# A change to a kernel

A Trainium2 kernel in raw Bass. Each change is traced through the code before it is run; then its result is given, and at the end why.

## The inputs

From the reference program:

~~~python
D_MODEL = 1024
BATCH = 1
SEQ = 512
DEPTH = 2
N_MIXERS = 2
N_POOL_LAYERS = (DEPTH + N_MIXERS - 1) // N_MIXERS
N_MLA_LAYERS = DEPTH // N_MIXERS
EXPAND = 2
POOL_WIDTH = EXPAND * D_MODEL
POOL_WINDOWS = (2, 4, 8, 16)
N_POOL_GROUPS = len(POOL_WINDOWS)
POOL_GROUP = POOL_WIDTH // N_POOL_GROUPS
N_HEADS = 16
QK_NOPE_DIM = 128
QK_ROPE_DIM = 64
QK_HEAD_DIM = QK_NOPE_DIM + QK_ROPE_DIM
V_HEAD_DIM = 128
Q_LORA_RANK = 384
KV_LORA_RANK = 256
MLA_WIDTH = N_HEADS * V_HEAD_DIM
MLA_IN_WIDTH = Q_LORA_RANK + KV_LORA_RANK + QK_ROPE_DIM + MLA_WIDTH
ROPE_THETA = 10000.0
Q_BLOCK = 128
EPS = 1e-6
DEPTH_2 = 1
CHUNK = 64
SGU_CHUNK = 128
HEAD_DIM = 64
D_ATTN = D_MODEL // 2
N_ATTN_HEADS = D_ATTN // HEAD_DIM
D_SGU = D_MODEL // 2
SGU_GROUP_DIM = 64
N_SGU_GROUPS = D_SGU // SGU_GROUP_DIM
D_MIX = D_ATTN + D_SGU
D_IN = 3 * D_ATTN + N_ATTN_HEADS + 2 * D_SGU
D_FF = -(-8 * D_MODEL // (3 * 256)) * 256
_drawn_inputs = setup_inputs
def setup_inputs(seed=0):
    out = dict(first_inputs(seed))
    for name, value in second_inputs(seed + 1).items():
        if name != "x":
            out[name + "_2"] = value
    return out
def setup_inputs(seed=0):
    import zlib
    import numpy as np
    out = dict(_drawn_inputs(seed))
    spreads = {}
    factors = {'pool_norm': 3.101,
     'pool_scale': 4.881,
     'mla_norm': 8.0,
     'mla_q_norm': 8.0,
     'mla_kv_norm': 8.0,
     'sgu_ln_g_2': 5.489,
     'sgu_ln_b_2': 32.084}
    for name, (base, spread) in spreads.items():
        noise = np.random.default_rng([zlib.crc32(name.encode()), seed]).standard_normal(out[name].shape)
        drawn = base * np.exp(spread * noise) if base else spread * noise
        out[name] = __import__('jax').numpy.asarray(drawn.astype(out[name].dtype))
    for name, factor in factors.items():
        out[name] = (out[name] * factor).astype(out[name].dtype)
    return out
~~~

## The kernel

This version passes the check below. Parts that the changes do not touch are left out, as marked.

~~~python
from contextlib import ExitStack
import numpy as np
import concourse.bass as bass
from concourse import mybir
P = 128
S = 512
NB = S // P
D = 1024
DC = D // P
POOL_W = 2048
WINDOWS = (2, 4, 8, 16)
PAD = max(WINDOWS)
PC = POOL_W // P
PG = PC // len(WINDOWS)
POOL_ORDER = [PG * (len(WINDOWS) - 1 - n % len(WINDOWS)) + n // len(WINDOWS) for n in range(PC)]
HEADS, NOPE, ROPE, VD = 16, 128, 64, 128
HALF = ROPE // 2
QC, KC = 384 // P, 256 // P
LC = QC + KC
MLA_SCALE = float(NOPE + ROPE) ** -0.5
GH = P // HALF
GROUPS = HEADS // GH
FOX_HEADS, FOX_D = 8, 64
FOX_PAIRS = FOX_HEADS // 2
D_ATTN = FOX_HEADS * FOX_D
SGU_G, SGU_D = 8, 64
D_SGU = SGU_G * SGU_D
AC = D_ATTN // P
SC = D_SGU // P
SGU_HALF = 64
# ... lines 31 to 36 stand in the diff
COLUMN = [sum(S - P * c for c in range(b)) for b in range(NB + 1)]
SCORE_BANK = (0, 0, 1, 2)
SCORE_AT = (0, P, 0, 0)
# ... lines 40 to 42 left out
COLUMN_SIZES = (("pool_norm", DC), ("pool_scale", PC), ("mla_norm", DC), ("q_norm", QC), ("kv_norm", KC),
                ("final_norm", DC), ("mix_norm", DC), ("out_norm", DC), ("ffn_norm", DC),
# ... lines 45 to 52 stand in the diff
MIX = (("q", 0), ("k", 0), ("z", 0), ("z", 1), ("v", 0), ("v", 1), ("v", 2), ("v", 3), ("q", 1), ("k", 1),
       ("q", 2), ("k", 2), ("z", 2), ("z", 3), ("q", 3), ("k", 3), ("z", 4), ("z", 5), ("z", 6), ("z", 7))
MIXED = {unit: TILE["mix"] + i for i, unit in enumerate(MIX)}
QUARTER = D_SGU // 2
GATED = QUARTER + FOX_HEADS
WIDE = 4 * GATED
WIDE_TILES = (MIXED["z", 0], MIXED["z", 1])
# ... lines 60 to 64 left out
RING = 4
RAW = 2
HALF_D = D // 2
AHEAD = RING - 1
GROUP_TILES = ((("k", 0), ("rope", 0), ("rope", 1)), (("k", 1), ("q", 0), ("q", 1)), (("k", 2), ("q", 2)),
               (("k", 3), ("q", 3)), tuple(("v", b) for b in range(NB)))
UNITS = [(kind, g, j) for g in range(GROUPS) for tile in GROUP_TILES for kind, j in tile]
# ... lines 72 to 83 stand in the diff
    turn_1, turns = max(1, -(-first // RING)), (n - tail) // RING
    done = min(turn_1 * RING, n)
    for unit in range(first, done):
        yield 0, unit
    if turns > turn_1 + 1:
        with engine.Fori(turn_1, turns) as turn:
            for j in range(RING):
                yield turn, j
        done = turns * RING
    for unit in range(done, n):
        yield 0, unit
def starts(turn, j, n):
    return isinstance(turn, int) and j < n
class NormSemaphores:
    def __init__(self, sem, stage, before, chunks, common):
        self.before, self.chunks = before, chunks
        self.mean, self.prepared, self.inv, self.xg_hi, self.xg_lo = common
        self.x_ready = sem(f"{stage}_x_ready") if stage != "pool" else None
        self.squared = sem(f"{stage}_squared")
        self.summed = sem(f"{stage}_summed")
class HeadSemaphores:
    def __init__(self, sem, kind):
        self.scores = sem(f"{kind}_scores")
        self.peaks = sem(f"{kind}_peaks")
        self.exped = sem(f"{kind}_exped")
        self.transposed = sem(f"{kind}_transposed")
        self.prob_t_hi = sem(f"{kind}_prob_t_hi")
# ... lines 111 to 117 stand in the diff
    X = mybir.AxisListType.X
    ctx = ExitStack()
    with ctx:
        def sem(name):
            return ctx.enter_context(nc.semaphore(name))
        def sb(name, shape, dtype=f32):
            return ctx.enter_context(nc.sbuf_tensor(name, shape, dtype))
        def place(kib, name, shape, dtype=f32):
            with ExitStack() as s:
                if kib:
                    s.enter_context(nc.sbuf_tensor(f"below_{name}", [P, int(kib * 256)], f32))
                return s.enter_context(nc.sbuf_tensor(name, shape, dtype))
        def plain(ap):
            return ap.bitcast(f32)
# ... lines 132 to 141 left out
        ones = sb("ones", [P, P])
        inv = sb("inv", [P, S])
# ... lines 144 to 146 left out
        inv_sum = sb("inv_sum", [P, 2, NB])
# ... lines 148 to 165 left out
        y_hi = place(48, "y_hi", [P, PC, S], f32r)
        y_lo = place(16, "y_lo", [P, PC, S], f32r)
# ... lines 168 to 170 left out
        cos, sin = place(153, "cos", [P, S]), place(155, "sin", [P, S])
        lat = place(126, "lat", [P, LC, S])
        mla_xg_hi, mla_xg_lo = (place(80 + 16 * i, f"mla_xg_{i}", [P, DC, S], f32r) for i in range(2))
# ... lines 174 to 176 left out
        lat_sq, lat_sqsum = place(112, "lat_sq", [P, LC, S]), place(122, "lat_sqsum", [P, 2, S])
        v_hi, v_lo = (place(76 + 8 * i, f"v_{i}", [P, NB, S], f32r) for i in range(2))
# ... lines 179 to 188 stand in the diff
        fv_hi, fv_lo = (place(48 + 8 * i, f"fv_{i}", [P, NB, D_ATTN], f32r) for i in range(2))
        c_parts = place(64, "c_parts", [FOX_HEADS, 4, S], f32r)
# ... lines 191 to 215 left out
        bank = [ctx.enter_context(nc.psum_tensor(f"bank{b}", [P, S], f32)) for b in range(8)]
        MEAN_BANK = 7
        def col(name, k=0):
            at = COLUMNS[name] + k
            return cols[:, at:at + 1]
        tile_loaded = [sem(f"tile_loaded_{i}") for i in range(RAW)]
        tile_hi, tile_lo, tile_used = sem("tile_hi"), sem("tile_lo"), sem("tile_used")
# ... lines 223 to 226 left out
        norm = {n: NormSemaphores(sem, n, before, DC * i, common)
# ... lines 228 to 235 left out
        y_hi_done, y_lo_done = sem("y_hi_done"), sem("y_lo_done")
        chunk_done = sem("chunk_done")
        pos_in, angle_ready, table_done = sem("pos_in"), sem("angle_ready"), sem("table_done")
        mla_evac, lat_squared, lat_summed = sem("mla_evac"), sem("lat_squared"), sem("lat_summed")
        lat_mean, lat_prepared, lat_inv = sem("lat_mean"), sem("lat_prepared"), sem("lat_inv")
        lat_ready, lat_hi_done, lat_lo_done = sem("lat_ready"), sem("lat_hi_done"), sem("lat_lo_done")
        rope_k_summed = sem("rope_k_summed")
# ... lines 243 to 250 stand in the diff
        inv_t_sum, inv_t_ready = sem("inv_t_sum"), sem("inv_t_ready")
        v_summed, fv_hi_done, fv_lo_done = sem("v_summed"), sem("fv_hi_done"), sem("fv_lo_done")
# ... lines 253 to 274 left out
        def wait_unit(engine, u):
            if ends_tile(u):
# ... lines 277 to 282 stand in the diff
            b, half = divmod(i, 2)
# ... lines 284 to 288 left out
        def _(sp):
            sp.dma_start(raw[:, 0, 0:D], stream[0]).then_inc(tile_loaded[0], 16)
            for i in range(4):
                sp.dma_start(x[:, 2 * i:2 * i + 2, :], x_in[:, 2 * i:2 * i + 2, :]).then_inc(x_loaded[i], 16)
            sp.dma_start(raw[:, 1, 0:D], stream[1]).then_inc(tile_loaded[1], 16)
            def load(turn, j):
                if not starts(turn, j, RAW):
                    sp.wait_ge(tile_lo, turn * RING + (j - RAW + 1))
                    if isinstance(turn, int) and j in WIDE_TILES:
                        sp.dma_start(raw[:, j % RAW, :], stream_wide[j - WIDE_TILES[0]]).then_inc(tile_loaded[j % RAW], 16)
                    else:
                        sp.dma_start(raw[:, j % RAW, 0:D], stream[turn * RING + j]).then_inc(tile_loaded[j % RAW], 16)
            def rope_rows(g, part, halves):
                if part == 0:
                    sp.wait_ge(turned_hi_done, 2 * g + 2)
                else:
                    sp.wait_ge(turned_lo_done, 2 * g + 2)
                for i in halves:
                    source, at = (turned_hi, turned_lo)[part], HALF * (2 * part + i)
# ... lines 308 to 321 stand in the diff
                if h == 0:
                    sp.wait_ge(c_ready, 1)
                    sp.wait_ge(stacked_ones, 1)
                if h >= 2:
                    sp.wait_ge(fox.scores, 3 * (h - 1))
                for at, which, source in ((0, 0, fq_hi), (FOX_D, 0, fq_lo), (0, 1, fq_hi), (0, 2, fk_hi), (FOX_D, 2, fk_hi),
                                          (0, 3, fk_lo)):
# ... lines 329 to 335 stand in the diff
                load(0, TILE["mix"] + i)
                for h in heads_after.get(i, ()):
                    stack_head(h)
            sp.wait_ge(fox.scores, 3 * FOX_HEADS)
            sp.dma_start(x[:], spill).then_inc(x_back, 16)
# ... lines 341 to 344 left out
            sp.wait_ge(stored, 16 * 2 * NB)
        @block.gpsimd
        def _(pool):
# ... lines 348 to 357 left out
            def low_tiles(n, first=0):
                for turn, j in sweep(pool, n, first=first):
                    pool.wait_ge(tile_hi, turn * RING + (j + 1))
# ... lines 361 to 371 stand in the diff
            for step, blocks in enumerate(((0, 1), (2, 3), (0, 1, 2, 3))):
                for b in blocks:
                    if step < 2:
# ... lines 375 to 379 left out
                        pool.tensor_tensor(zv[:, b, :], zv[:, b, :], ln_b[:], ALU.add).then_inc(zvn_ready, 1)
# ... lines 381 to 384 left out
                    low_tiles(TILE["mix"] + i + 1, first=TILE["mix"] + i)
            low_tiles(N_TILES, first=TILE["mix"] + 24)
        @block.scalar
        def _(act):
            own = [0]
            def settle(instruction):
                own[0] += 1
                instruction.then_inc(asteps, 1)
                act.wait_ge(asteps, own[0])
            def split_tile(stage, turn, j):
                t = TILE[stage] + j + AHEAD
                if isinstance(turn, int) and t >= N_TILES:
                    return
                act.wait_ge(tile_loaded[t % RAW], turn * (16 * RING // RAW) + 16 * (t // RAW + 1))
                if not starts(turn, t, RING):
                    act.wait_ge(tile_used, turn * RING + (t - RING + 1))
                width = WIDE if isinstance(turn, int) and t in WIDE_TILES else D
                act.activation(w_hi[:, t % RING, 0:width], raw[:, t % RAW, 0:width], ACT.Copy).then_inc(tile_hi, 1)
# ... lines 403 to 414 left out
            split_tile("pool_u", 0, -3)
# ... lines 416 to 420 left out
            split_tile("pool_u", 0, -2)
# ... lines 422 to 426 left out
                    split_tile("pool_u", 0, -1)
            for n in range(PC):
                split_tile("pool_u", 0, n)
# ... lines 430 to 435 left out
                split_tile("pool_z", 0, n)
# ... lines 437 to 459 left out
                split_tile("pool_group", 0, n)
# ... lines 461 to 465 left out
            out_stage("pool_out", lambda k: norm_in_chunk(norm["mla"], k, mla_xg_hi, mla_sq, mla_sqsum, lambda c: col("mla_norm", c)))
            def unit_high(u):
# ... lines 468 to 473 stand in the diff
            def prepare_tile(g, i):
# ... lines 475 to 481 stand in the diff
            def prepare(g, j):
                for i in (j,) if j < GH - 1 else (j, GH):
                    prepare_tile(g, i)
            def turn_split(g):
                act.wait_ge(turned, 2 * g + 2)
                if g:
                    act.wait_ge(rope_q_in, 256 * g)
# ... lines 489 to 500 stand in the diff
                if u == LC + 1:
# ... lines 502 to 505 left out
                    act.activation(rope_k_hi[:], bank[5][:], ACT.Copy).then_inc(rope_k_hi_done, 1)
                if u == LC + 3:
                    for i in range(LC):
                        act.wait_ge(lat_ready, i + 1)
                        act.activation(lat_hi[:, i, :], lat[:, i, :], ACT.Copy).then_inc(lat_hi_done, 1)
                if u > LC + 1:
                    n = u - LC - 2
                    act.wait_ge(mla_evac, LC + 1 + n + 1)
# ... lines 514 to 521 stand in the diff
                    if b == 0 and h:
                        act.wait_ge(s.transposed, NB * h)
# ... lines 524 to 527 left out
            def normalise_last(h, target, before=0):
                b = NB - 1
                act.wait_ge(sum_inverted, before + h + 1)
                act.activation(target[:, ROW[b]:ROW[b + 1]], target[:, ROW[b]:ROW[b + 1]], ACT.Copy,
                               scale=inv_sum[:, h % 2, b:b + 1]).then_inc(probs, 1)
            def transposed_high(s, h, target, blocks=range(NB)):
                if h:
                    act.wait_ge(s.weighted, h)
                for b in blocks:
                    act.wait_ge(s.transposed, NB * h + b + 1)
                    act.activation(target[:, COLUMN[b]:COLUMN[b + 1]], bank[3 + b % 2][:, 0:S - P * b],
                                   ACT.Copy).then_inc(s.prob_t_hi, 1)
# ... lines 540 to 544 left out
            for h in range(HEADS):
                g, j = h // GH + 1, h % GH
                transposed_high(mla, h, prob_t_hi)
                if h + 1 < HEADS:
# ... lines 549 to 560 stand in the diff
            for k in range(14, PC):
                y_high(k, PC)
            n = norm["mix"]
            def mix_norm_chunk(k):
                act.wait_ge(n.x_ready, k + 1)
                act.activation(mix_xg_hi[:, k, :], x[:, k, :], ACT.Copy, scale=gain12[:, k:k + 1]).then_inc(n.xg_hi, 1)
# ... lines 567 to 577 left out
                split_tile("mix", 0, i - AHEAD)
# ... lines 579 to 687 left out
            def act_high(turn, n):
                index = turn * 2 + n
# ... lines 690 to 724 left out
        def _(dve):
            own = [0]
            def settle(instruction):
                own[0] += 1
                instruction.then_inc(steps, 1)
                dve.wait_ge(steps, own[0])
# ... lines 731 to 734 left out
            def sum_chunk(n, k, pairs):
                if k:
# ... lines 737 to 739 left out
                    for total, square in pairs:
                        dve.tensor_tensor(total, total, square(k), ALU.add).then_inc(n.summed, 1)
# ... lines 742 to 744 left out
            def norm_mean(n, b, source_scale=1.0 / D):
                dve.wait_ge(n.mean, n.before + 1)
                settle(dve.tensor_scalar(mean_sq[:], b[:], source_scale, EPS, ALU.mult, ALU.add))
# ... lines 748 to 754 stand in the diff
                    if k < DC:
                        take_bank(stage, n, k)
                    if k:
                        norm_chunk(n, k - 1, xg_hi, xg_lo, gain, [(sqsum[:], lambda c: sq[:, c % 2, :])])
# ... lines 759 to 798 left out
                dve.wait_ge(tile_used, TILE["pool_u"] + c + 1)
# ... lines 800 to 814 left out
                dve.wait_ge(tile_used, TILE["pool_z"] + c + 1)
# ... lines 816 to 824 left out
                    dve.wait_ge(tile_used, TILE["pool_group"] + c // 2 + 1)
# ... lines 826 to 836 left out
            def unit_low(u):
                kind, g, j = u
                hi, lo = {"k": (k_hi, k_lo), "q": (q_hi, q_lo), "v": (v_hi, v_lo)}[kind]
                dve.wait_ge(unit_hi, hi_units(u))
                dve.tensor_tensor(lo[:, j, :], bank[UNIT_BANK[UNIT[u]]][:], plain(hi[:, j, :]), ALU.subtract).then_inc(unit_evac, 1)
            def turn_half(g, j):
                u = ("rope", g, j)
                source = bank[UNIT_BANK[UNIT[u]]][:]
                wait_unit(dve, u)
                if j == 0:
                    if g:
                        dve.wait_ge(turned_lo_done, 2 * g)
                        dve.wait_ge(turned_hi_done, 2 * g)
                    settle(dve.tensor_tensor(turned_1[:], source, cos[:], ALU.mult))
                    dve.tensor_tensor(turned_2[:], source, sin[:], ALU.mult).then_inc(unit_evac, 1)
                else:
                    settle(dve.tensor_tensor(rope_t[:], source, sin[:], ALU.mult))
# ... lines 854 to 860 stand in the diff
                    dve.wait_ge(turned_hi_done, 2 * g + i + 1)
                    dve.tensor_tensor(turned_lo[:, i, :], t[:], plain(turned_hi[:, i, :]), ALU.subtract).then_inc(turned_lo_done, 1)
            def prepare_tile(g, i):
                for kind, k in GROUP_TILES[i]:
                    if kind == "rope":
# ... lines 866 to 872 stand in the diff
                source = bank[u % 4][:]
                if u < LC:
                    dve.tensor_tensor(lat[:, u, :], source, inv[:], ALU.mult).then_inc(mla_evac, 1)
                elif u == LC:
                    dve.wait_ge(table_done, 2)
                    dve.tensor_tensor(rope_a[0:ROPE, :], bank[u % 4][0:ROPE, :], cos[0:ROPE, :], ALU.mult)
                    dve.scalar_tensor_tensor(rope_a[ROPE:P, :], bank[u % 4][ROPE:P, :], col("rope_sign")[ROPE:P, :],
                                             sin[ROPE:P, :], ALU.mult, ALU.mult).then_inc(mla_evac, 1)
                    dve.wait_ge(mla_evac, LC + 1)
                    dve.tensor_tensor(rope_a[:], rope_a[:], inv[:], ALU.mult).then_inc(rope_k_ready, 1)
# ... lines 883 to 911 left out
            def peaks(s, h, scale, banks):
                for i in banks:
                    blocks = ((0, 1), (2,), (3,))[i]
                    dve.wait_ge(s.scores, 3 * h + i + 1)
                    if h >= 2:
                        dve.wait_ge(s.exped, NB * (h - 1))
                    for b in blocks:
                        target = bank[i][:, SCORE_AT[b]:SCORE_AT[b] + P * (b + 1)]
                        t = dve.tensor_tensor_reduce(out=target, in0=target, in1=mask[:, S - P * (b + 1):], scale=-scale, scalar=LARGEST,
                                                     op0=ALU.add, op1=ALU.min, accum_out=neg_peak[:, h % 2, b:b + 1])
                    t.then_inc(s.peaks, 1)
            def normalise(s, h, prob, before=0):
                dve.wait_ge(s.exped, NB * (h + 1))
                dve.reciprocal(inv_sum[:, h % 2, :], row_sum[:, h % 2, :]).then_inc(sum_inverted, 1)
                dve.wait_ge(sum_inverted, before + h + 1)
# ... lines 927 to 929 left out
            def transposed_low(s, h, hi, lo, blocks):
                for b in blocks:
                    dve.wait_ge(s.prob_t_hi, NB * h + b + 1)
# ... lines 933 to 938 stand in the diff
                prepare_tile(0, j)
            peaks(mla, 0, MLA_SCALE, (0, 1, 2))
            normalise(mla, 0, prob)
            prepare_tile(0, GH)
            for h in range(HEADS):
# ... lines 944 to 961 stand in the diff
            for k in range(DC + 1):
                if k < DC:
                    take_bank("mla_out", n, k)
                if k:
                    norm_chunk(n, k - 1, mix_xg_hi, mix_xg_lo, lambda c: gain12[:, c:c + 1], pairs)
            dve.wait_ge(n.mean, n.before + 1)
            settle(dve.tensor_scalar(mean_sq[:], bank[6][:], 1.0 / D, EPS, ALU.mult, ALU.add))
            dve.reciprocal(mean_sq[:], mean_sq[:]).then_inc(n.prepared, 1)
            dve.wait_ge(n.inv, n.before + 1)
            dve.wait_ge(n.mean, n.before + 2)
# ... lines 972 to 1031 left out
            def gate_groups(groups):
                dve.wait_ge(z_gelu, 2)
                for g in groups:
                    dve.wait_ge(sgu_mixed, g // 2 * 2 + 2)
                    mine = zu[:, :, SGU_D * g:SGU_D * (g + 1)]
                    at = NB * SGU_D * (g % 2)
# ... lines 1038 to 1130 left out
            def act_low(turn, n):
                index = turn * 2 + n
# ... lines 1133 to 1167 left out
        def _(pe):
            def three(target, a_hi, a_lo, b_hi, b_lo, start, stop):
                pe.matmul(target, a_hi, b_hi, start=start, stop=False)
                pe.matmul(target, a_hi, b_lo, start=False, stop=False)
                return pe.matmul(target, a_lo, b_hi, start=False, stop=stop)
            def wblock(t, i, width=P):
                return w_hi[:, t % RING, width * i:width * (i + 1)], w_lo[:, t % RING, width * i:width * (i + 1)]
            def wait_tile(turn, t):
                pe.wait_ge(tile_lo, turn * RING + (t + 1))
            def projection(stage, turn, j, b, xg_hi, xg_lo, first=None):
                t = TILE[stage] + j
                wait_tile(turn, t)
                for k in range(DC):
                    if first is not None:
                        pe.wait_ge(first.xg_lo, first.chunks + k + 1)
                    last = three(b[:], *wblock(t, k), xg_hi[:, k, :], xg_lo[:, k, :], k == 0, k == DC - 1)
                last.then_inc(tile_used, 1)
# ... lines 1185 to 1200 stand in the diff
                    pe.wait_ge(in_evac, turn * RING + (j - 3))
                projection("pool_u", turn, j, bank[j % 4], pool_xg_hi, pool_xg_lo, n if starts(turn, j, 1) else None)
# ... lines 1203 to 1205 left out
            for turn, j in sweep(pe, PC):
                pe.wait_ge(in_evac, turn * RING + (PC + j - 3))
                projection("pool_z", turn, j, bank[j % 4], pool_xg_hi, pool_xg_lo)
            for i in range(PC * PG // 8):
# ... lines 1210 to 1213 left out
                for half in range(2):
# ... lines 1215 to 1219 left out
                    for k in range(PG):
                        last = three(bank[c % 4][:], *wblock(t, PG * half + k), pooled_hi[:, PG * group + k, :],
                                     pooled_lo[:, PG * group + k, :], k == 0, k == PG - 1)
                    last.then_inc(tile_used if half else half_tile, 1)
            out_product("pool_out", 0)
            def unit(u):
# ... lines 1226 to 1235 stand in the diff
                if kind == "v":
                    for c in range(KC):
                        hi, lo = wblock(t, c, S)
                        a = slice(P * j, P * (j + 1))
                        last = three(b[:], lat_hi[:, QC + c, a], lat_lo[:, QC + c, a], hi, lo, c == 0, c == KC - 1)
                else:
                    first, chunks, base = QC if kind == "k" else 0, CHUNKS_OF[kind], unit_place(kind, j)[1]
                    for c in range(chunks):
                        last = three(b[:], *wblock(t, base + c), lat_hi[:, first + c, :], lat_lo[:, first + c, :],
                                     c == 0, c == chunks - 1)
                last.then_inc(tile_used if ends_tile(u) else unit_done, 1)
            def prepare_tile(g, i):
                for kind, k in GROUP_TILES[i]:
# ... lines 1249 to 1255 stand in the diff
                    pe.wait_ge(mla_evac, u - 3)
                if u == EARLY:
                    pe.wait_ge(lat_lo_done, LC)
# ... lines 1259 to 1263 left out
                if u == LC + 1:
                    pe.wait_ge(rope_k_ready, 1)
                    pe.matmul(bank[5][:], fold[:], rope_a[:], start=True, stop=True).then_inc(rope_k_summed, 1)
                    for i in range(2):
# ... lines 1268 to 1274 stand in the diff
                    i, at, n = SCORE_BANK[b], SCORE_AT[b], P * (b + 1)
                    if h and b != 1:
                        pe.wait_ge(mla.exped, NB * (h - 1) + (2, 3, 4)[i])
                    target = bank[i][:, at:at + n]
                    a = slice(P * b, P * (b + 1))
                    three(target, q_hi[:, j, a], q_lo[:, j, a], k_hi[:, j, 0:n], k_lo[:, j, 0:n], True, False)
                    pe.matmul(target, rope_q[:, g % 2, j, a], rope_k_hi[:, 0:n], start=False, stop=False)
                    last = pe.matmul(target, rope_q[:, g % 2, j, a], rope_k_lo[:, 0:n], start=False, stop=True)
                    if b:
                        last.then_inc(mla.scores, 1)
# ... lines 1285 to 1293 left out
            def weigh_mla(h):
# ... lines 1295 to 1301 stand in the diff
                    r = slice(COLUMN[b], COLUMN[b + 1])
                    last = three(bank[5][:, P * b:S], v_hi[:, b, a], v_lo[:, b, a], prob_t_hi[:, r], prob_t_lo[:, r],
                                 b == 0, b == NB - 1)
                last.then_inc(mla.weighted, 1)
# ... lines 1306 to 1325 stand in the diff
            def sgu_tile(i, blocks=range(NB)):
                t = MIXED["z", i]
                wait_tile(0, t)
                for b in blocks:
# ... lines 1330 to 1334 left out
                    at = QUARTER * (b % 2)
# ... lines 1336 to 1380 left out
            def sgu_mix(groups):
                for g in groups:
# ... lines 1383 to 1388 left out
                    at = NB * SGU_D * (g % 2)
                    three(bank[SGU_BANK[g // 2]][:, at:at + NB * SGU_D].rearrange("p (b d) -> p b d", b=NB), ws_hi[:, w],
                          ws_lo[:, w], zvn_hi[:, :, c], zvn_lo[:, :, c], True, True).then_inc(sgu_mixed, 1)
            def scores_fox(h, banks):
                slot, tail = stacked[:, h % 2], FOX_D + 4
                pe.wait_ge(head_stacked[h % 2], 8 * 16 * (h // 2 + 1))
                for i in banks:
                    blocks = ((0, 1), (2,), (3,))[i]
# ... lines 1397 to 1540 left out
def kernel(x, positions, pool_norm, pool_w_in, pool_w_group, pool_scale, pool_w_out, mla_norm, mla_w_in,
# ... lines 1542 to 1554 left out
    stream = np.zeros((N_TILES, P, 8 * P), np.float32)
# ... lines 1556 to 1559 left out
    def outputs(tile, w, at=0):
        for k in range(w.shape[0] // P):
            put(tile, at + P * k, rows(w, k))
# ... lines 1563 to 1568 left out
    for name, w in (("pool_out", pool_w_out), ("mla_out", mla_w_out)):
        chunks = w.shape[0] // P
# ... lines 1571 to 1575 left out
    for n in range(LC):
        outputs(t + n, mla_w_in[:, P * n:P * (n + 1)])
    half_1 = mla_w_in[:, LC * P:LC * P + HALF]
    half_2 = mla_w_in[:, LC * P + HALF:LC * P + ROPE]
# ... lines 1580 to 1586 stand in the diff
        group = slice(GH * g, GH * (g + 1))
        for tile in GROUP_TILES[:GH]:
            for kind, j in tile:
# ... lines 1590 to 1599 left out
        for i, kind in enumerate(("q", "k")):
# ... lines 1601 to 1603 left out
    stream_wide = np.zeros((len(WIDE_TILES), P, WIDE), np.float32)
    for c in range(4):
        at = gates + FOX_HEADS + (D_SGU if c < 2 else 0) + QUARTER * (c % 2)
        for k in range(DC):
            part = rows(w_in, k)[:, at:at + QUARTER]
# ... lines 1609 to 1626 left out
    columns = np.concatenate([as_columns(v) for v in (
        pool_norm, pool_scale, mla_norm, mla_q_norm, mla_kv_norm, final_norm, mix_norm, out_norm, ffn_norm,
        b_s, np.tile(inv_freq, GH), sign)], axis=1)
    counts = np.tile((1.0 / np.arange(1, PAD + 1)).astype(np.float32), (P, 1))
    lines = np.tile(np.concatenate([b_f, ln_g, ln_b, final_norm_2]), (P, 1))
    arrays = {
# ... lines 1633 to 1639 left out
        "stream_wide": stream_wide,
    }
    arrays = {k: np.ascontiguousarray(v) for k, v in arrays.items()}
# ... lines 1643 to 1649 stand in the diff
~~~

## The check

Each version is built for the chip and then run in the instruction-level simulator with its race detector on. The run must end, and the outputs must be finite and agree with the reference within bounds. A version can fail by a data race, a semaphore race, a deadlock, NaN or inf, wrong values, a read of memory that it has not written, or a refusal by the build. The simulator fills memory that was never written with NaN and refuses most reads of bytes that still belong to an earlier tile. The race detector takes semaphore waits and drains, with what follows from them, as order. Queue order serves between TensorE's matmuls and transposes, except in the row-tile case below; on another engine it does not order a compute instruction's write after an earlier compute instruction's read, whatever the distance. It also counts as data races, when nothing orders them, two engines on one PSUM bank and 32-partition quadrant, reads included; two matmuls from different row tiles of one tiling mode into one bank and quadrant; and two Pool instructions in which different Q7 cores both read or both write the same 16 partitions, the cores being counted from each operand's start partition. A wait on an engine's compute instruction covers its earlier compute instructions. Most reads of SBUF or PSUM bytes last written under another tensor's name are refused, padding included.

## Change 1, to the kernel above

~~~diff
--- before.py
+++ after.py
@@ -31,6 +31,7 @@
 FF = 2816
 FC = FF // P
 EPS = 1e-6
+ZN = PC - 3
 MASKED = -1e30
 LARGEST = 3e38
 ROW = [P * b * (b + 1) // 2 for b in range(NB + 1)]
@@ -45,8 +46,8 @@
                 ("b_s", SGU_G), ("inv_freq", 1), ("rope_sign", 1))
 COLUMNS = {name: sum(n for _, n in COLUMN_SIZES[:i]) for i, (name, _) in enumerate(COLUMN_SIZES)}
 N_COLUMNS = sum(n for _, n in COLUMN_SIZES)
-TILE_SIZES = (("pool_u", PC), ("pool_z", PC), ("pool_group", PC * PG // 8), ("pool_out", PC), ("mla_in", LC + 1 + PC + 1),
-              ("heads", 5 * GROUPS - 1), ("mla_out", PC), ("mix", 20),
+TILE_SIZES = (("pool_u", PC), ("pool_z", PC), ("pool_group", PC * PG // 8), ("pool_out", PC), ("mla_in", LC + 1 + ZN + 1),
+              ("heads", 5 * GROUPS - 1), ("mla_late", PC - ZN), ("mla_out", PC), ("mix", 20),
               ("mix_out", DC), ("ffn_up", 2 * FC), ("ffn_down", FC))
 TILE = {name: sum(n for _, n in TILE_SIZES[:i]) for i, (name, _) in enumerate(TILE_SIZES)}
 N_TILES = sum(n for _, n in TILE_SIZES)
@@ -72,12 +73,15 @@
 UNIT = {u: i for i, u in enumerate(UNITS)}
 UNIT_BANK = [(4 + i) % 8 for i in range(10)] + [6, 7, 5, 6] + [6 + i % 2 for i in range(14, len(UNITS))]
 CHUNKS_OF = {"k": KC, "q": QC, "rope": QC}
+ZX_PARTS = ((108, 3), (143, 3), (72, 1), (64, 1))
+OUT_BANK = {"pool_out": 4, "mla_out": 7}
+ZX_AT = [(i, c) for i, (_, n) in enumerate(ZX_PARTS) for c in range(n)]
 def unit_place(kind, j):
     for i, tile in enumerate(GROUP_TILES):
         if (kind, j) in tile:
             before = tile[:tile.index((kind, j))]
             return i, 0 if kind == "v" else sum(CHUNKS_OF[k] for k, _ in before)
-EARLY = LC + 1 + PC - 3
+EARLY = LC + 1 + ZN - 3
 def group_tile(g, i):
     return TILE["mla_in"] + EARLY if (g, i) == (0, 0) else TILE["heads"] - 1 + len(GROUP_TILES) * g + i
 def sweep(engine, n, tail=0, first=0):
@@ -111,7 +115,7 @@
         self.prob_t_lo = sem(f"{kind}_prob_t_lo")
         self.weighted = sem(f"{kind}_weighted")
         self.out = sem(f"{kind}_out")
-def build(nc, x_in, stream, columns, counts_in, positions, rows_in, w_s, stream_wide, spill, out):
+def build(nc, x_in, stream, columns, counts_in, positions, rows_in, w_s, stream_wide, spill, xg_spill, out):
     f32, f32r, i32 = mybir.dt.float32, mybir.dt.float32r, mybir.dt.int32
     ACT = mybir.ActivationFunctionType
     ALU = mybir.AluOpType
@@ -179,10 +183,11 @@
         k_hi, k_lo = (place(8 * i, f"k_{i}", [P, GH, S], f32r) for i in range(2))
         q_hi, q_lo = (place(92 + 8 * i, f"q_{i}", [P, GH, S], f32r) for i in range(2))
         rope_q = place(112, "rope_q", [P, 2, GH, S], f32r)
+        zx = [place(at, f"zx_{i}", [P, n, 2, S], f32r) for i, (at, n) in enumerate(ZX_PARTS)]
         prob = place(128, "prob", [P, ROW[NB]])
         prob_t_hi, prob_t_lo = (place(133 + 5 * i, f"prob_t_{i}", [P, COLUMN[NB]], f32r) for i in range(2))
         turned_1, turned_2 = place(72, "turned_1", [P, S]), place(74, "turned_2", [P, S])
-        rope_t = place(143, "rope_t", [P, S])
+        rope_t, rope_2 = place(143, "rope_t", [P, S]), place(108, "rope_2", [P, S])
         turned_hi, turned_lo = (place(145 + 4 * i, f"turned_hl_{i}", [P, 2, S], f32r) for i in range(2))
         fq_hi, fq_lo = (place(16 + 8 * i, f"fq_{i}", [P, FOX_PAIRS, S], f32r) for i in range(2))
         fk_hi, fk_lo = (place(32 + 8 * i, f"fk_{i}", [P, FOX_PAIRS, S], f32r) for i in range(2))
@@ -243,8 +248,10 @@
         rope_k_ready, rope_k_hi_done, rope_k_lo_done = sem("rope_k_ready"), sem("rope_k_hi_done"), sem("rope_k_lo_done")
         mz_silu = sem("mz_silu")
         x_spilled, x_back = sem("x_spilled"), sem("x_back")
+        zx_spilled, zx_back = sem("zx_spilled"), sem("zx_back")
         unit_done, unit_hi, unit_evac = sem("unit_done"), sem("unit_hi"), sem("unit_evac")
         turned, turned_hi_done, turned_lo_done, rope_q_in = sem("turned"), sem("turned_hi_done"), sem("turned_lo_done"), sem("rope_q_in")
+        rope_copied, turn_steps, y_last_done = sem("rope_copied"), sem("turn_steps"), sem("y_last_done")
         mla, fox = HeadSemaphores(sem, "mla_head"), HeadSemaphores(sem, "fox_head")
         probs, sum_inverted = sem("head_probs"), sem("sum_inverted")
         qk_ready, qk_hi, qk_lo = sem("qk_ready"), sem("qk_hi"), sem("qk_lo")
@@ -277,6 +284,10 @@
                 engine.wait_ge(tile_used, unit_tile(u) + 1)
             else:
                 engine.wait_ge(unit_done, sum(not ends_tile(o) for o in UNITS[:UNIT[u] + 1]))
+        def by_scalar(u):
+            return u[0] == "rope" and u[1] > 0 and u[2] == 1
+        def evacuated(u):
+            return sum(not by_scalar(o) for o in UNITS[:UNIT[u] + 1])
         def hi_units(u):
             return sum(o[0] != "rope" for o in UNITS[:UNIT[u] + 1])
         def store(engine, i):
@@ -308,14 +319,25 @@
                     for h in range(GH):
                         sp.dma_start(plain(rope_q[at:at + HALF, g % 2, h, :]),
                                      plain(source[HALF * h:HALF * h + HALF, i, :])).then_inc(rope_q_in, 16)
+            def reload(i):
+                first, n = ZX_AT.index((i, 0)), ZX_PARTS[i][1]
+                sp.dma_start(plain(zx[i][:]), xg_spill[:, first:first + n, :, :]).then_inc(zx_back, 16)
             for turn, j in sweep(sp, TILE["heads"]):
                 load(turn, j)
-            for i in range(5 * GROUPS):
+            for i in range(5 * GROUPS + 1):
                 load(0, TILE["heads"] + i)
                 if i < 4:
                     rope_rows(0, i // 2, (i % 2,))
-                elif i >= 8 and (i - 3) % 5 < 2:
-                    rope_rows((i - 3) // 5, (i - 3) % 5, (0, 1))
+                elif i >= 9 and (i - 4) % 5 < 2:
+                    rope_rows((i - 4) // 5, (i - 4) % 5, (0, 1))
+            sp.wait_ge(mla.scores, 3 * 12)
+            sp.wait_ge(zx_spilled, 32)
+            sp.wait_ge(rope_q_in, 256 * GROUPS)
+            for i in range(3):
+                reload(i)
+            load(0, TILE["heads"] + 5 * GROUPS + 1)
+            sp.wait_ge(tile_used, group_tile(GROUPS - 1, GH) + 1)
+            reload(3)
             def stack_head(h):
                 pair, rows, slot = h // 2, slice(FOX_D * (h % 2), FOX_D * (h % 2 + 1)), plain(stacked[:, h % 2])
                 sp.wait_ge(qk_lo, 2 * pair + 2)
@@ -329,7 +351,7 @@
                     sp.dma_start(slot[at:at + FOX_D, which, :], plain(source[rows, pair, :])).then_inc(head_stacked[h % 2], 16)
                 for at, which, part in ((FOX_D, 1, 0), (FOX_D + 2, 3, 2)):
                     sp.dma_start(slot[at:at + 2, which, :], plain(c_parts[h:h + 1, part:part + 2, :])).then_inc(head_stacked[h % 2], 16)
-            for turn, j in sweep(sp, TILE["mix"], first=TILE["heads"] + 5 * GROUPS):
+            for turn, j in sweep(sp, TILE["mix"], first=TILE["heads"] + 5 * GROUPS + 2):
                 load(turn, j)
             heads_after = {11: (0, 1), 13: (2, 3), 17: (4, 5), 19: (6,), 21: (7,)}
             for i in range(26):
@@ -361,11 +383,31 @@
                     width = WIDE if isinstance(turn, int) and j in WIDE_TILES else D
                     pool.tensor_tensor(w_lo[:, j % RING, 0:width], raw[:, j % RAW, 0:width], plain(w_hi[:, j % RING, 0:width]),
                                        ALU.subtract).then_inc(tile_lo, 1)
-            low_tiles(TILE["mla_out"] + RING)
-            for k in range(PC):
-                pool.wait_ge(y_hi_done, PC + k + 1)
-                pool.tensor_tensor(y_lo[:, k, :], z[:, k, :], plain(y_hi[:, k, :]), ALU.subtract).then_inc(y_lo_done, 1)
-            first = TILE["mla_out"] + RING
+            def turn_rows(g):
+                pool.wait_ge(unit_evac, evacuated(("rope", g, 0)))
+                pool.wait_ge(rope_copied, g)
+                for i, (t, table, op) in enumerate(((turned_1, sin, ALU.subtract), (turned_2, cos, ALU.add))):
+                    pool.tensor_tensor(rope_t[:], rope_2[:], table[:], ALU.mult).then_inc(turn_steps, 1)
+                    pool.wait_ge(turn_steps, 2 * g - 1 + i)
+                    pool.tensor_tensor(t[:], t[:], rope_t[:], op).then_inc(turned, 1)
+                    pool.wait_ge(turned, 2 * g + i + 1)
+                for i, t in enumerate((turned_1, turned_2)):
+                    pool.wait_ge(turned_hi_done, 2 * g + i + 1)
+                    pool.tensor_tensor(turned_lo[:, i, :], t[:], plain(turned_hi[:, i, :]), ALU.subtract).then_inc(turned_lo_done, 1)
+            first = 0
+            for g in range(1, GROUPS):
+                low_tiles(group_tile(g, 0) + AHEAD + 1, first=first)
+                first = group_tile(g, 0) + AHEAD + 1
+                turn_rows(g)
+            low_tiles(TILE["mla_out"] + 1, first=first)
+            first = TILE["mla_out"] + 1
+            for n, chunks in enumerate((range(0, 4), range(4, 6), range(6, 10), ())):
+                if n:
+                    low_tiles(first + 1, first=first)
+                    first += 1
+                for k in chunks:
+                    pool.wait_ge(y_hi_done, PC + k + 1)
+                    pool.tensor_tensor(y_lo[:, k, :], z[:, k, :], plain(y_hi[:, k, :]), ALU.subtract).then_inc(y_lo_done, 1)
             low_tiles(TILE["mix"], first=first)
             for i in range(20):
                 low_tiles(TILE["mix"] + i + 1, first=TILE["mix"] + i)
@@ -468,6 +510,7 @@
                 kind, g, j = u
                 if u == ("k", 0, 0):
                     act.wait_ge(x_spilled, 16)
+                    act.wait_ge(zx_spilled, 32)
                 target = {"k": k_hi, "q": q_hi, "v": v_hi}[kind]
                 wait_unit(act, u)
                 act.activation(target[:, j, :], bank[UNIT_BANK[UNIT[u]]][:], ACT.Copy).then_inc(unit_hi, 1)
@@ -475,7 +518,14 @@
                 for n, (kind, k) in enumerate(GROUP_TILES[i]):
                     if kind != "rope":
                         unit_high((kind, g, k))
-                    if n == 0:
+                    elif by_scalar((kind, g, k)):
+                        wait_unit(act, (kind, g, k))
+                        if g > 1:
+                            act.wait_ge(turned, 2 * g)
+                        act.activation(rope_2[:], bank[UNIT_BANK[UNIT[(kind, g, k)]]][:], ACT.Copy).then_inc(rope_copied, 1)
+                    if g and i == 1 and n == 0:
+                        turn_split(g)
+                    if n == (1 if g and i == 1 else 0):
                         t = group_tile(g, i)
                         stage = "mla_in" if t < TILE["heads"] else "heads"
                         split_tile(stage, 0, t - TILE[stage])
@@ -489,12 +539,16 @@
                 for i, t in enumerate((turned_1, turned_2)):
                     act.activation(turned_hi[:, i, :], t[:], ACT.Copy).then_inc(turned_hi_done, 1)
             act.dma_start(spill, x[:]).then_inc(x_spilled, 16)
-            for u in range(LC + 1 + PC):
+            for u in range(LC + 1 + ZN):
                 if u == EARLY:
                     prepare_tile(0, 0)
                 split_tile("mla_in", 0, u + int(u >= EARLY))
                 if u == 0:
                     norm_root(norm["mla"])
+                if u == 1:
+                    act.wait_ge(norm["mla"].xg_lo, norm["mla"].chunks + DC)
+                    for i, part in enumerate((mla_xg_hi, mla_xg_lo)):
+                        act.dma_start(xg_spill[:, :, i, :], plain(part[:])).then_inc(zx_spilled, 16)
                 if 1 <= u <= LC:
                     act.wait_ge(mla_evac, u)
                     act.activation(lat_sq[:, u - 1, :], lat[:, u - 1, :], ACT.Square).then_inc(lat_squared, 1)
@@ -514,8 +568,8 @@
                     act.activation(z[:, n, :], z[:, n, :], ACT.Silu).then_inc(mz_silu, 1)
                 if u == EARLY:
                     turn_split(0)
-            act.wait_ge(mla_evac, LC + 1 + PC)
-            act.activation(z[:, PC - 1, :], z[:, PC - 1, :], ACT.Silu).then_inc(mz_silu, 1)
+            act.wait_ge(mla_evac, LC + 1 + ZN)
+            act.activation(z[:, ZN - 1, :], z[:, ZN - 1, :], ACT.Silu).then_inc(mz_silu, 1)
             def exps(s, h, target):
                 for b in range(NB):
                     act.wait_ge(s.peaks, 3 * h + SCORE_BANK[b] + 1)
@@ -549,12 +603,18 @@
                     exps(mla, h + 1, prob)
                     normalise_last(h + 1, prob)
                 if g < GROUPS:
-                    if j == 1:
-                        turn_split(g)
                     prepare(g, j)
-                elif h == 12:
+                elif h < HEADS - 1:
+                    split_tile("mla_late", 0, h - 12)
+                else:
                     split_tile("mla_out", 0, 0)
-                for k in {12: range(0, 4), 13: range(4, 8), 14: (8, 9), 15: range(10, 14)}.get(h, ()):
+                if h > 12:
+                    n = h - 13 + ZN
+                    act.wait_ge(mla_evac, LC + 1 + n + 1)
+                    act.activation(z[:, n, :], z[:, n, :], ACT.Silu).then_inc(mz_silu, 1)
+                    if h + 2 < HEADS:
+                        settle(act.activation(inv_sum[:, h % 2, 0:1], ones[:, 0:1], ACT.Exp))
+                for k in {12: range(0, 4), 13: range(4, 6), 14: range(6, 10), 15: range(10, 14)}.get(h, ()):
                     y_high(k, PC)
             act.wait_ge(mla.weighted, HEADS)
             act.dma_start(x[:], spill).then_inc(x_back, 16)
@@ -748,7 +808,7 @@
                 dve.reciprocal(mean_sq[:], mean_sq[:]).then_inc(n.prepared, 1)
             def take_bank(stage, n, k):
                 dve.wait_ge(tile_used, TILE[stage] + 2 * (k + 1))
-                dve.tensor_tensor(x[:, k, :], bank[(k + 4) % 8][:], x[:, k, :], ALU.add).then_inc(n.x_ready, 1)
+                dve.tensor_tensor(x[:, k, :], bank[(k + OUT_BANK[stage]) % 8][:], x[:, k, :], ALU.add).then_inc(n.x_ready, 1)
             def residual(stage, name, xg_hi, xg_lo, sq, sqsum, gain):
                 n = norm[name]
                 for k in range(DC + 1):
@@ -854,7 +914,7 @@
                     dve.tensor_tensor(turned_1[:], turned_1[:], rope_t[:], ALU.subtract).then_inc(turned, 1)
                     dve.wait_ge(turned, 2 * g + 1)
                     dve.tensor_tensor(rope_t[:], source, cos[:], ALU.mult).then_inc(unit_evac, 1)
-                    dve.wait_ge(unit_evac, UNIT[u] + 1)
+                    dve.wait_ge(unit_evac, evacuated(u))
                     dve.tensor_tensor(turned_2[:], turned_2[:], rope_t[:], ALU.add).then_inc(turned, 1)
             def turned_low(g):
                 for i, t in enumerate((turned_1, turned_2)):
@@ -866,7 +926,7 @@
                         turn_half(g, k)
                     else:
                         unit_low((kind, g, k))
-            for u in range(LC + 1 + PC):
+            for u in range(LC + 1 + ZN):
                 if u == EARLY:
                     prepare_tile(0, 0)
                 dve.wait_ge(tile_used, TILE["mla_in"] + u + 1 + int(u >= EARLY))
@@ -933,6 +993,10 @@
                     dve.tensor_tensor(lo[:, COLUMN[b]:COLUMN[b + 1]], bank[3 + b % 2][:, 0:S - P * b],
                                       plain(hi[:, COLUMN[b]:COLUMN[b + 1]]), ALU.subtract).then_inc(s.prob_t_lo, 1)
             def prepare(g, j):
+                if j == 0:
+                    unit_low(("k", g, 0))
+                    turn_half(g, 0)
+                    return
                 for i in (j,) if j < GH - 1 else (j, GH):
                     prepare_tile(g, i)
             for j in range(1, GH):
@@ -944,18 +1008,23 @@
                 g, j = h // GH + 1, h % GH
                 transposed_low(mla, h, prob_t_hi, prob_t_lo, (0, 1))
                 if h + 1 < HEADS:
-                    peaks(mla, h + 1, MLA_SCALE, (0,))
+                    peaks(mla, h + 1, MLA_SCALE, (0, 1))
                 transposed_low(mla, h, prob_t_hi, prob_t_lo, (2, 3))
                 if h + 1 < HEADS:
-                    peaks(mla, h + 1, MLA_SCALE, (1, 2))
+                    peaks(mla, h + 1, MLA_SCALE, (2,))
                     normalise(mla, h + 1, prob)
                 dve.wait_ge(mla.weighted, h + 1)
                 dve.wait_ge(mz_silu, h + 1)
                 dve.tensor_tensor(z[:, h, :], bank[5][:], z[:, h, :], ALU.mult).then_inc(mla.out, 1)
                 if g < GROUPS:
-                    if j == 1:
-                        turned_low(g)
                     prepare(g, j)
+                elif h < HEADS - 1:
+                    n = h - 12
+                    dve.wait_ge(tile_used, TILE["mla_late"] + n + 1)
+                    dve.tensor_tensor(z[:, ZN + n, :], bank[6 + n % 2][:], inv[:], ALU.mult).then_inc(mla_evac, 1)
+            for k in range(10, PC):
+                dve.wait_ge(y_hi_done, PC + k + 1)
+                dve.tensor_tensor(y_lo[:, k, :], z[:, k, :], plain(y_hi[:, k, :]), ALU.subtract).then_inc(y_last_done, 1)
             n = norm["mix"]
             dve.wait_ge(x_back, 16)
             pairs = [(mix_sqsum[:, i, :], lambda c, i=i: mix_sq[:, c % 2, i, :]) for i in range(2)]
@@ -1185,16 +1254,21 @@
             def mean(sem_in, value, total, b, sem_out):
                 pe.wait_ge(sem_in, value)
                 pe.matmul(b[:], ones[:], total, start=True, stop=True).then_inc(sem_out, 1)
-            def out_product(stage, before):
-                for turn, j in sweep(pe, PC, tail=PC):
-                    t = TILE[stage] + j
-                    wait_tile(turn, t)
-                    for i in range(8):
-                        k = 8 * (j % 2) + i
-                        if j < 2:
-                            pe.wait_ge(y_lo_done, before + k + 1)
-                        last = three(bank[(j // 2 + 4) % 8][:], *wblock(t, i), y_hi[:, k, :], y_lo[:, k, :], k == 0, k == PC - 1)
+            def out_tile(stage, j, before, part):
+                t = TILE[stage] + j
+                wait_tile(0, t)
+                for i in part:
+                    k = 8 * (j % 2) + i
+                    if j < 2 and before and k >= 10:
+                        pe.wait_ge(y_last_done, k - 9)
+                    elif j < 2:
+                        pe.wait_ge(y_lo_done, before + k + 1)
+                    last = three(bank[(j // 2 + OUT_BANK[stage]) % 8][:], *wblock(t, i), y_hi[:, k, :], y_lo[:, k, :], k == 0, k == PC - 1)
+                if part[-1] == 7:
                     last.then_inc(tile_used, 1)
+            def out_product(stage, before, first=0):
+                for j in range(first, PC):
+                    out_tile(stage, j, before, range(8))
             n = norm["pool"]
             for turn, j in sweep(pe, PC):
                 if not starts(turn, j, 4):
@@ -1226,10 +1300,12 @@
                 kind, g, j = u
                 i = UNIT[u]
                 before = [n for n in range(i) if UNIT_BANK[n] == UNIT_BANK[i]]
-                if before:
-                    pe.wait_ge(unit_evac, before[-1] + 1)
+                if before and by_scalar(UNITS[before[-1]]):
+                    pe.wait_ge(rope_copied, UNITS[before[-1]][1])
+                elif before:
+                    pe.wait_ge(unit_evac, evacuated(UNITS[before[-1]]))
                 elif i == 4:
-                    pe.wait_ge(mla_evac, LC + 1 + PC)
+                    pe.wait_ge(mla_evac, LC + 1 + ZN)
                 t = unit_tile(u)
                 wait_tile(0, t)
                 b = bank[UNIT_BANK[i]]
@@ -1249,7 +1325,7 @@
                     unit((kind, g, k))
             pe.wait_ge(made, 3)
             n = norm["mla"]
-            for u in range(LC + 1 + PC):
+            for u in range(LC + 1 + ZN):
                 if u < 4:
                     pe.wait_ge(n.x_ready, u + 5)
                 else:
@@ -1268,7 +1344,7 @@
                         mean(lat_summed, i + 1, lat_sqsum[:, i, :], bank[6 + i], lat_mean)
             def scores_mla(h, blocks):
                 g, j = divmod(h, GH)
-                pe.wait_ge(unit_evac, UNIT[("q", g, j if h else GH - 1)] + 1)
+                pe.wait_ge(unit_evac, evacuated(("q", g, j if h else GH - 1)))
                 if j == 0:
                     pe.wait_ge(rope_q_in, 256 * (g + 1))
                 for b in blocks:
@@ -1295,7 +1371,7 @@
                 if h:
                     pe.wait_ge(mla.out, h)
                 j = h % GH
-                pe.wait_ge(unit_evac, UNIT[("v", h // GH, NB - 1)] + 1)
+                pe.wait_ge(unit_evac, evacuated(("v", h // GH, NB - 1)))
                 for b in range(NB):
                     pe.wait_ge(mla.prob_t_lo, NB * h + b + 1)
                     a = slice(VD * j, VD * (j + 1))
@@ -1306,20 +1382,37 @@
             def prepare(g, j):
                 for i in (j,) if j < GH - 1 else (j, GH):
                     prepare_tile(g, i)
+            def late_gate(n):
+                t = TILE["mla_late"] + n
+                wait_tile(0, t)
+                pe.wait_ge(zx_back, 16 * len(ZX_PARTS))
+                if n < 2:
+                    pe.wait_ge(unit_evac, evacuated(UNITS[-2 + n]))
+                else:
+                    pe.wait_ge(mla_evac, LC + 1 + ZN + 1)
+                for k in range(DC):
+                    i, c = ZX_AT[k]
+                    last = three(bank[6 + n % 2][:], *wblock(t, k), zx[i][:, c, 0, :], zx[i][:, c, 1, :], k == 0, k == DC - 1)
+                last.then_inc(tile_used, 1)
             for j in range(1, GH):
                 prepare_tile(0, j)
             scores_mla(0, range(NB))
             prepare_tile(0, GH)
             for h in range(HEADS):
                 g, j = h // GH + 1, h % GH
-                for blocks in ((0, 1), (2, 3)):
+                for blocks, behind in (((0, 1), (0, 1, 2)), ((2, 3), (3,))):
                     transposes(mla, h, prob, probs, NB * (h + 1), blocks)
                     if h + 1 < HEADS:
-                        scores_mla(h + 1, blocks)
+                        scores_mla(h + 1, behind)
+                    else:
+                        pe.wait_ge(mla_evac, LC + 1 + ZN + 2)
+                        out_tile("mla_out", 0, PC, range(4) if blocks[0] == 0 else range(4, 8))
                 weigh_mla(h)
                 if g < GROUPS:
                     prepare(g, j)
-            out_product("mla_out", PC)
+                elif h < HEADS - 1:
+                    late_gate(h - 12)
+            out_product("mla_out", PC, 1)
             n = norm["mix"]
             def qk_tile(m):
                 projection("mix", 0, MIXED["qk"[m % 2], m // 2] - TILE["mix"], bank[QK_BANK[m]], mix_xg_hi, mix_xg_lo, n if m == 0 else None)
@@ -1580,7 +1673,7 @@
     outputs(t + LC, np.concatenate([half_1, half_2, half_2, half_1], axis=1))
     for n in range(PC):
         at = LC * P + ROPE + P * n
-        outputs(t + LC + 1 + n + int(LC + 1 + n >= EARLY), mla_w_in[:, at:at + P])
+        outputs(t + LC + 1 + n + int(LC + 1 + n >= EARLY) if n < ZN else TILE["mla_late"] + n - ZN, mla_w_in[:, at:at + P])
     w_q = mla_w_q_b.reshape(QC * P, HEADS, NOPE + ROPE)
     w_kv = mla_w_kv_b.reshape(KC * P, HEADS, NOPE + VD)
     for g in range(GROUPS):
@@ -1643,7 +1736,8 @@
     nc = bacc.Bacc("TRN2", target_bir_lowering=False, num_devices=1)
     args = [nc.dram_tensor(k, v.shape, mybir.dt.from_np(v.dtype), kind="ExternalInput").ap() for k, v in arrays.items()]
     spill = nc.dram_tensor("spill", (P, DC, S), mybir.dt.float32, kind="Internal").ap()
+    xg_spill = nc.dram_tensor("xg_spill", (P, DC, 2, S), mybir.dt.float32, kind="Internal").ap()
     out = nc.dram_tensor("out", (P, NB, D), mybir.dt.float32, kind="ExternalOutput").ap()
-    build(nc, *args, spill, out)
+    build(nc, *args, spill, xg_spill, out)
     r = run_bass_kernel_spmd(nc, [arrays], core_ids=[0])
     return r.results[0]["out"].transpose(1, 0, 2).reshape(1, S, D)
~~~

### Trace

1. The hunks in order.
 - `ZN = 13`. `mla_in` shrinks to 6+13+1 = 20 tiles, and `mla_late` (3 tiles) sits between `heads` (19) and `mla_out`.
 - `ZX_PARTS`, `OUT_BANK`, `EARLY` = 5+1+10 = 16.
 - New `xg_spill`, `zx` at KiB 108, 143, 72 and 64; `rope_2` at 108.
 - New semaphores `zx_spilled`, `zx_back`, `rope_copied`, `turn_steps`, `y_last_done`; helpers `by_scalar`, `evacuated`.
 - SP: rope rows one tile later, reloads, shifted sweep.
 - Pool: `turn_rows` for g≥1, interleaved y_lo for k<10.
 - ACT: xg spill, `rope_2` copy, moved `turn_split`, late silu.
 - DVE: `take_bank` bank, prepare(g,0), peaks split, late gates, y_lo for k≥10.
 - PE: `out_tile`, `late_gate`, score order.
 - Host: tile placement.

2. Tile counts. The old `mla_in` was 5+1+16+1 = 23; now 20, plus 3 late, so `mla_out` keeps its index. TILE: pool_u 0, pool_z 16, pool_group 32, PC*PG//8 = 8 tiles, pool_out 40, mla_in 56, heads 76, mla_late 95, mla_out 98, mix 114. `group_tile(0,0)` = 56+16 = 72; `group_tile(g,i)` = 75+5g+i, so (3,4) = 94 and mla_late starts at 95. The host writes n=13..15 to 95..97. Closed.

3. SP load sequence. `sweep(sp, 76)` loads tiles 0..75. Loop i in 0..20 loads 76..96. Then `load(0, 76+21)` = 97, and the later sweep starts at 76+22 = 98. No tile is missed.

4. Could SP block? Load t waits `tile_lo` ≥ t-1. Before 97, SP waits `mla.scores` 36 (scores of heads 0..11), `zx_spilled` 32, `rope_q_in` 1024. Total rope DMAs: each (g, part, half) is 4 increments of 16, hence 4·4·16 = 256 per g, 1024 in all. The i range: i≥9 with (i-4)%5<2 gives i=9,10 (g=1), 14,15 (g=2), 19,20 (g=3). The last is included. `mla.scores` 36 requires head 11 scores, which need group 2, whose tiles are 86..89 and 90 at most; all are loaded. Head 11's PE prepare(3,3) comes after scores(11). Tiles 94, 95, 96 are already loaded, so reload and 97 follow. Late gate n=0 waits `zx_back` 64, which needs reload(3), which waits `tile_used` ≥ 95, the last v tile, used in prepare(3,3) at h=11. But tile 97 is loaded before it and waits `tile_lo` ≥ 96, thus low of tile 95; that needs `tile_hi` 96, and ACT's split of 95 waits `tile_used` ≥ 92. Fine.

5. When does ACT split tile 95? `split_tile(stage,0,n)` splits t = TILE+n+3. prepare_tile(3,4) has t=94, so it splits 97, whose raw slot needs load 97. ACT splits 97 inside prepare(3,3) at h=11, waiting `tile_loaded`. Load 97 waits on `mla.scores` 36, already produced by PE at h=10, and `rope_q_in` 1024. The latter needs `turned_lo_done` 8 from Pool's `turn_rows(3)`, done at tile (3,1). No cycle. Split of 98 at h=12 needs `tile_used` 95. At h=12,13,14 ACT splits `mla_late`+0..2+3 = 98,99,100; at h=15, 101. Load 98 follows reload(3): fine.

6. Pool. g=1: `low_tiles(80+4=84)` lows tiles 0..83, then `turn_rows(1)`; low 83 needs split 83 by ACT at group_tile(1,0)=80. `turn_rows(1)` waits `unit_evac` for ("rope",1,0), which DVE evacuates in prepare(1,0) at h=0 through `turn_half(g,0)`. The PE unit rope 1,0 uses tile 80, lowered. `rope_copied` ≥1 is ACT's, in prepare_tile(1,0) at h=0. ACT order in tile (g,0): k high, split 83 (n==0), rope 0 not `by_scalar` and not k, rope 1 copied. Then `turned_hi_done` 3,4 come from `turn_split(1)` in (1,1) after n==0, that is after unit ("k",1,1), whose tile is 81, lowered already. Good. With g≥1 and i==1, the split of 84 comes at n==1 after `turn_split`. Closed without a cycle.

7. `turn_half(g,0)` by DVE. It waits `turned_lo_done` 2g and `turned_hi_done` 2g, then writes `turned_1`, `turned_2`. Pool then reads them in place after `unit_evac`. `turn_steps` values: g=1: 1,2; g=2: 3,4. Pool's expression 2g-1+i gives 1,2 for g=1. `rope_t` second write follows a wait on `turned`. Across groups Pool waits `unit_evac` and `turned`. `rope_t` at 143 was written last by DVE in group 0 and read before `turned` 2: Pool is ordered through DVE's later `unit_evac`. Same-name reads of `rope_t` bytes are fine.

8. `rope_2` at 108..110 KiB: does it overlap `q_lo` (92+8 = 100..108)? No: `q_lo` ends at 108. `rope_q` starts at 112 (16 KiB to 128). `zx_0` has 3·2·2 KiB = 12 KiB: 108..120, overlapping `rope_q` slot 0 (112..120, g even) and `rope_2`. Slot 1 (g=3, heads 12..15) is 120..128, intact. The last readers of slot 0 are heads 8..11, covered by scores 36. `rope_2`'s readers in Pool finish before `rope_q_in` 1024. Closed.

9. `zx_1` 143..155 overlaps `rope_t` 143..145 and turned_hi/lo 145..153 and `cos` begins at 153, so 153..155 covers `cos`. `cos` last read by Pool in `turn_rows(3)`, before `turned_lo_done` 8, hence before `rope_q_in` 1024. `zx_2` at 72 (4 KiB) covers turned_1/2. `zx_3` at 64..68: `lat_hi`/`lat_lo` presumably lie there (left out), read by group tiles, guarded by `tile_used` 95. `prob_t_lo` at 138..143 ends exactly there: 10·128·4 = 5 KiB.

10. Is the spill ordered before `k_hi`… overwriting? `mla_xg_lo` is 96..112 and `mla_xg_hi` 80..96. `q_hi`, `v_hi` at 76.. and `rope_2` reuse it. ACT waits `zx_spilled` 32 before ("k",0,0). `unit_high` of q follows. But `lat_sq` at 112 does not overlap. DVE's `unit_low` follows `unit_hi`; `turned_1` and `turned_2` at 72..76 are outside. The PE reads of xg finish at u=18 before group unit 4's wait. ("k",0,0), at EARLY, writes 0..2 and 8..10 KiB only. The order holds.

11. Does the ACT spill at u=1 wait on complete data? It waits `xg_lo` only; low depends on high, which ACT wrote itself, and DVE's low subtract reads it after `xg_hi`. Covered through semaphores.

12. Unit evacuation counts. `evacuated` drops the three scalar ropes. Does any left-out line still count `UNIT+1`? Printed users were all changed. ("rope",0,1) still increments on DVE: `by_scalar` needs g>0. PE on reuse of a bank last used by ("rope",g,1) waits `rope_copied` ≥ g. Right.

13. Is `unit_evac` a single-engine counter? DVE only. Good. `turned` is DVE for g=0 and Pool later; Pool's first follows `unit_evac` of ("rope",1,0), after both DVE adds, and DVE waits `turned_hi_done` 2 first. Ordered.

14. DVE prepare(g,0) evacuates k and rope 0 but not rope 1; the next tiles use `prepare_tile(g,i)` for i≥1. Nothing is skipped.

15. PE scores. scores(h+1) blocks (0,1,2) now precede transposes of blocks 2,3. For b=2, PE waits `mla.exped` 4(h)+3 with h+1; exped of head h block 2 comes before. Bank 1 of head h is read by exps and peaks. ACT exps(h+1) write `prob` after transposed. DVE: peaks (0,1) needs scores 3(h+1)+2, given by PE before transposes 2,3; no cycle. DVE `transposed_low` of (2,3) uses banks 3,4, and ACT's `transposed_high` runs over all blocks. Consistent.

16. `late_gate(n)` banks 6,7,6. n=0 waits the evacuation of UNITS[-2], n=1 UNITS[-1]: v units in banks 6 and 7 alternately, UNITS length 4·14 = 56, index 54 → bank 6, 55 → 7. n=2 waits `mla_evac` 20, DVE's read of n=0. DVE increments `mla_evac` 20,21,22 against LC+1+ZN = 19. ACT at h=13 waits 20. At h=15 PE waits `mla_evac` 21, then uses bank 7 for `out_tile` 0. Correct, since n=1 was in bank 7.

17. `mla_out` banks: j//2+7 mod 8 gives 7,0,1,2,3,4,5,6. Bank 0 (j=2) is after head 15's exps, transposed already. Banks 3,4 need `prob_t_lo`, waited for by weigh. Bank 5 (j=12) is read by DVE for head 15, and `y_last_done` 6 covers it. But the norm means afterwards: `bank[6]` is k=7 in `take_bank`, and DVE reads `bank[6]` for the mean; the mean matmul must wait for `x_ready`, in left-out lines. Previously bank 3 was last, with k=2 in bank 6. The means follow all chunks' squares summed, which need `x_ready` 8, so bank 6 is free. What of bank 7, second mean, k=0: free. The mix projection banks `QK_BANK` are left out; an early qk tile with `first` waits on `xg_lo` chunk by chunk, starting at chunk 0, which shows only banks 7 and 0 (k=0, 1) taken. With `QK_BANK[0]` among those free before (old bank 4 for k=0), would it hit an untaken bank now? PE would wait for `xg_lo` 1, which only shows `x_ready` 2. If `QK_BANK[0]` is 4, formerly k=0's bank, then now k=5's result in bank 4 could be overwritten before DVE takes it. `QK_BANK` is unprinted, and only banks 7 and 0 are surely safe.

18. y_hi and y_lo regions: y_lo at 16..48, y_hi at 48..80 KiB (PC·2 = 32 KiB). `zx_3` is at 64..68 and `zx_2` at 72..76, inside `y_hi`: chunks 8,9 cover 64..68 and chunks 12,13 cover 72..76. `v_hi` at 76..84 covers chunks 14,15, which are written after `weighted`. ACT writes `y_hi` 6..9 at h=14, 10..13 at h=15. The last zx reader is `late_gate(2)` at PE h=14, issued after weigh(14).

19. Is ACT's write of chunks 8,9 at h=14 ordered after `late_gate(2)`? ACT at h=14 waits `mla_evac` 21 (n=14), that is gate 1, not gate 2. y_high waits are left out (`mla.out` k+1 presumably). `exps(h+1)` for 15 rests on scores 15, issued before `late_gate(2)`. So what orders it? The author places 6..9 at h=14 after `mla_evac` 21; gate 2 needs `mla_evac` 20 and tile 97 and starts after weigh(14).

20. Check ACT's loop at h=14 again: `transposed_high(14)`, exps(15), `normalise_last(15)`, `split_tile("mla_late",0,2)` = 97+3 = 100, which waits `tile_used` ≥ 100-4+1 = 97. `tile_used` 97 means tiles 0..96, so gate 1. h=15 splits 101 and waits `tile_used` 98 = gate 2. Thus at h=14 only gate 1 is proven finished, while gate 2 reads `zx[3]` (64..68) as its last chunk k=7 and y_high(8), y_high(9) write those bytes. The new `settle(... inv_sum ...)` runs only for h=13 and orders only ACT. Chunks 12,13 come at h=15, after split 101: safe.

21. Could y_high's hidden wait close it? It would wait `mla.out` k+1, i.e. 9 or 10, long past. PE `late_gate(2)` runs after weigh(14), needing `prob_t_lo` of head 14, so DVE work follows ACT's. ACT's route to y_high(8) at h=14 passes exps(15), depending on peaks and scores of head 15, which PE issues before weigh(14). Nothing orders ACT behind gate 2.
 - Bytes: `zx[3]` chunk 64..68; `y_hi` starts at 48, k=8 at 48+16 = 64. The overlap is exact.
 - Is y_hi f32r [P,16,512] = 32 KiB? Yes.

22. `settle` at h=13 also writes `inv_sum[:, 1, 0:1]` by Exp, a table preload. Head 13's slot 1 was read by DVE normalise(13) and then reciprocal(15) rewrites slot 1 after exps(15) at h=14, ordered by exped. The h%2 slot of head 13 is consumed earlier. Values stay harmless.

23. Weighing. The certain item is the unordered pair: the PE read of `zx[3]` in `late_gate(2)` and ACT's write of `y_hi` chunks 8 and 9 at h=14. ACT gets ahead in practice, since it needs only `tile_used` 97, so gate 2 could even read y values. Every other wait traced closes, apart from the unseen `QK_BANK`. The forecast is a data race, reported before values are compared.

Verdict before the run: it fails with a data race (chance of passing: 14 in 100).

### Result

The version read memory that it had not written, or went out of bounds.

~~~text
RuntimeError: Attempt to read data for sbuf tensor zx_3 (id: 115) accessed memory that's potentially conflicting with
  - y_hi (line 133, 
~~~

## Trying a fix

Step 20 found it: the refused `zx_3` read is `zx[3]` in `late_gate(2)`, whose KiB 64..68 `y_high(8)` and `y_high(9)` rewrite as `y_hi`. The message is cut after that name. Writing both chunks at h=15, behind `tile_used` 98, supplies the missing order.

~~~diff
--- before.py
+++ after.py
@@ -615,5 +615,5 @@
                     if h + 2 < HEADS:
                         settle(act.activation(inv_sum[:, h % 2, 0:1], ones[:, 0:1], ACT.Exp))
-                for k in {12: range(0, 4), 13: range(4, 6), 14: range(6, 10), 15: range(10, 14)}.get(h, ()):
+                for k in {12: range(0, 4), 13: range(4, 6), 14: range(6, 8), 15: range(8, 14)}.get(h, ()):
                     y_high(k, PC)
             act.wait_ge(mla.weighted, HEADS)
~~~

At h=15 the split of tile 101 waits `tile_used` 98, so the third late gate has ended before chunks 8..13 are written. Pool now holds the low part of tile 101 until `y_hi_done` reaches chunk 9, but ACT splits 101 first and PE needs only chunks 0..7 before head 15 is weighed, so no cycle forms. The open risk is step 17: the unseen `QK_BANK` against the rotated output banks. A pass is somewhat likelier than not. Chance of passing: 62 in 100.

The patched version passed the check.

The run confirms that the order of chunks 8 and 9 behind gate 2 was the missing piece and that no second fault showed in the check; the patched version was not run on a chip. The patch cures the fault. It gives up writing these two chunks during head 14. The try's word "now" is wrong about Pool: its low part of tile 101 followed chunk 9 before the patch too, and the patch only moves `y_high(8)` and `y_high(9)` behind ACT's split of tile 101. A wait for `tile_used` 98 before `y_high(8)` at h = 14 looks like another place to mend; it was not run.

## Why change 1 failed

The rule that decides is the check's: most reads of bytes last written under another tensor's name are refused. The shared bytes and the missing wait are the code's. The body of `y_high` is left out; that no wait in it covers gate 2 is inferred from the refused read and from the patched version's pass.

Before the change all sixteen gates ran inside `mla_in` and read `mla_xg_hi` and `mla_xg_lo`, from 80 KiB up, above all of `y_hi`. So chunks 8 and 9 could already be written at h = 14.

A chip could be harmed too: the Trainium skill's architecture page says engines run in parallel and order only through semaphores, so gate 2 could multiply by `y_hi` values. That is not run.

The trace in hindsight. Steps 19 to 21 found the cause. Step 23 went wrong in the class: it forecast "a data race, reported before values are compared", without testing which report comes first. Step 23 itself says "ACT gets ahead in practice", and with the write first, PE's read of `zx_3` is one that the check refuses. The printed code supports that order: PE issues the scores of head 15 before `weigh_mla(14)`, and then k = 7 is the last of gate 2's eight chunks, so ACT has that whole stretch. The exact timing needed a run, but the lean was visible.

Step 17's second suspicion, an early `mix` projection in a bank not yet taken, stayed open. The patched version keeps `OUT_BANK` and the same `take_bank`, and it passes, so the check found no fault there; `QK_BANK` is not printed, so the page cannot show what rules the fault out.

Step 4 also has a slip: it gives group 2's tiles as "86..89 and 90 at most", but by step 2's own formula, 75 + 5g + i, they are 85..89. All are loaded either way, so its conclusion stands.

To carry over. When a reloaded buffer shares bytes with a later output, match each output chunk to the last reader of those bytes and check that the writer's wait covers that very reader, not the one before. If the writer tends to arrive first and the names differ, the refusal of the read may come before a race report, as here.
